# Single-core raw Bass implementation of the whole two-layer model: short convolution, stick-breaking attention and the PEER expert layers, with manual semaphores

A Trainium2 kernel in raw Bass, reviewed for correctness before it was run.

## The reference

~~~python
import jax, jax.numpy as jnp
from jax import lax
import numpy as np
D_MODEL = 1024
BATCH = 1
SEQ = 256
DEPTH = 2
N_A_LAYERS = DEPTH // 2
N_B_LAYERS = DEPTH - N_A_LAYERS
CONV_WIDTH = 3
SB_HEADS = 16
SB_HEAD_DIM = D_MODEL // SB_HEADS
Q_BLOCK = 128
PEER_HEADS = 8
PEER_N_KEYS = 128
PEER_N_EXPERTS = PEER_N_KEYS * PEER_N_KEYS
PEER_KEY_DIM = 128
PEER_QUERY_DIM = 2 * PEER_KEY_DIM
PEER_TOPK = 16
TOKEN_CHUNK = 128
RMS_EPS = 1e-6
kernel_name = "yoco_shortconv_stickbreaking_peer"
def rmsnorm(x, g):
    xf = x.astype(jnp.float32)
    y = xf * lax.rsqrt(jnp.mean(xf * xf, axis=-1, keepdims=True) + RMS_EPS)
    return (y * g.astype(jnp.float32)).astype(x.dtype)
def short_conv_mixer(xn, w_in, conv_k, w_out):
    L = xn.shape[1]
    b_gate, c_gate, h = jnp.split(xn @ w_in, 3, axis=-1)
    u = c_gate * h
    up = jnp.pad(u, ((0, 0), (CONV_WIDTH - 1, 0), (0, 0)))
    conv = up[:, 0:L] * conv_k[0]
    for i in range(1, CONV_WIDTH):
        conv = conv + up[:, i:i + L] * conv_k[i]
    return (b_gate * conv) @ w_out
def stick_breaking_attention(q, k, v):
    B, S, H, Dh = q.shape
    nb = S // Q_BLOCK
    scale = Dh ** -0.5
    q_blocks = q.reshape(B, nb, Q_BLOCK, H, Dh).transpose(1, 0, 3, 2, 4)
    k_pos = jnp.arange(S)
    def one_block(args):
        q_blk, blk = args
        z = jnp.einsum('bhqd,bhkd->bhqk', q_blk, k).astype(jnp.float32) * scale
        q_pos = blk * Q_BLOCK + jnp.arange(Q_BLOCK)
        causal = k_pos[None, :] < q_pos[:, None]
        log_not = jnp.where(causal, jax.nn.log_sigmoid(-z), 0.0)
        after = lax.cumsum(log_not, axis=3, reverse=True) - log_not
        w = jnp.where(causal, jnp.exp(jax.nn.log_sigmoid(z) + after), 0.0)
        return jnp.einsum('bhqk,bhkd->bhqd', w.astype(v.dtype), v)
    out = lax.map(one_block, (q_blocks, jnp.arange(nb)))
    return out.transpose(1, 0, 3, 2, 4).reshape(B, S, H * Dh)
def peer_ffn(xn, w_query, subkeys, u_tbl, v_tbl):
    B, S, D = xn.shape
    tok = xn.reshape(-1, TOKEN_CHUNK, D)
    def one_chunk(xc):
        C = xc.shape[0]
        q = (xc @ w_query).reshape(C, PEER_HEADS, 2, PEER_KEY_DIM)
        s = jnp.einsum('chpd,hpnd->chpn', q, subkeys).astype(jnp.float32)
        s1, i1 = lax.top_k(s[:, :, 0], PEER_TOPK)
        s2, i2 = lax.top_k(s[:, :, 1], PEER_TOPK)
        cand = (s1[..., :, None] + s2[..., None, :]).reshape(C, PEER_HEADS, PEER_TOPK * PEER_TOPK)
        top_s, top_c = lax.top_k(cand, PEER_TOPK)
        idx = (jnp.take_along_axis(i1, top_c // PEER_TOPK, axis=-1) * PEER_N_KEYS
               + jnp.take_along_axis(i2, top_c % PEER_TOPK, axis=-1))
        gate = jax.nn.softmax(top_s, axis=-1)
        act = jax.nn.gelu(jnp.einsum('chkd,cd->chk', u_tbl[idx], xc).astype(jnp.float32), approximate=False)
        coef = (gate * act).astype(xc.dtype)
        return jnp.einsum('chk,chkd->cd', coef, v_tbl[idx])
    return lax.map(one_chunk, tok).reshape(B, S, D)
def setup_inputs(seed: int = 0) -> dict:
    key = jax.random.key(seed)
    ks = jax.random.split(key, 16)
    D = D_MODEL
    f32 = jnp.float32
    nrm = lambda k, shape, s: jax.random.normal(k, shape, f32) * s
    return {
        "x": nrm(ks[0], (BATCH, SEQ, D), 1.0),
        "norm_mix": 1.0 + nrm(ks[1], (DEPTH, D), 0.02),
        "norm_ffn": 1.0 + nrm(ks[2], (DEPTH, D), 0.02),
        "conv_w_in": nrm(ks[3], (N_A_LAYERS, D, 3 * D), D ** -0.5),
        "conv_kernel": nrm(ks[4], (N_A_LAYERS, CONV_WIDTH, D), CONV_WIDTH ** -0.5),
        "conv_w_out": nrm(ks[5], (N_A_LAYERS, D, D), D ** -0.5),
        "norm_kv": 1.0 + nrm(ks[6], (D,), 0.02),
        "w_kv": nrm(ks[7], (D, 2 * SB_HEADS * SB_HEAD_DIM), D ** -0.5),
        "attn_w_q": nrm(ks[8], (N_B_LAYERS, D, SB_HEADS * SB_HEAD_DIM), D ** -0.5),
        "attn_w_o": nrm(ks[9], (N_B_LAYERS, SB_HEADS * SB_HEAD_DIM, D), D ** -0.5),
        "peer_w_query": nrm(ks[10], (DEPTH, D, PEER_HEADS * PEER_QUERY_DIM), D ** -0.5),
        "peer_subkeys": nrm(ks[11], (DEPTH, PEER_HEADS, 2, PEER_N_KEYS, PEER_KEY_DIM), PEER_KEY_DIM ** -0.5),
        "peer_u": nrm(ks[12], (DEPTH, PEER_N_EXPERTS, D), D ** -0.5),
        "peer_v": nrm(ks[13], (DEPTH, PEER_N_EXPERTS, D), PEER_HEADS ** -0.5),
        "norm_final": 1.0 + nrm(ks[14], (D,), 0.02),
    }
def reference(x, norm_mix, norm_ffn, conv_w_in, conv_kernel, conv_w_out, norm_kv, w_kv,
              attn_w_q, attn_w_o, peer_w_query, peer_subkeys, peer_u, peer_v, norm_final):
    B, S, D = x.shape
    h = x
    k_shared = None
    v_shared = None
    for layer in range(DEPTH):
        xn = rmsnorm(h, norm_mix[layer])
        if layer < N_A_LAYERS:
            h = h + short_conv_mixer(xn, conv_w_in[layer], conv_kernel[layer], conv_w_out[layer])
        else:
            j = layer - N_A_LAYERS
            q = (xn @ attn_w_q[j]).reshape(B, S, SB_HEADS, SB_HEAD_DIM)
            h = h + stick_breaking_attention(q, k_shared, v_shared) @ attn_w_o[j]
        h = h + peer_ffn(rmsnorm(h, norm_ffn[layer]), peer_w_query[layer], peer_subkeys[layer],
                         peer_u[layer], peer_v[layer])
        if layer == N_A_LAYERS - 1:
            k_flat, v_flat = jnp.split(rmsnorm(h, norm_kv) @ w_kv, 2, axis=-1)
            k_shared = k_flat.reshape(B, S, SB_HEADS, SB_HEAD_DIM).transpose(0, 2, 1, 3)
            v_shared = v_flat.reshape(B, S, SB_HEADS, SB_HEAD_DIM).transpose(0, 2, 1, 3)
    return rmsnorm(h, norm_final)
_drawn_inputs = setup_inputs
def setup_inputs(seed=0):
    import zlib
    import numpy as np
    out = dict(_drawn_inputs(seed))
    spreads = {}
    factors = {'norm_kv': 3.89, 'norm_final': 2.877}
    for name, (base, spread) in spreads.items():
        noise = np.random.default_rng([zlib.crc32(name.encode()), seed]).standard_normal(out[name].shape)
        drawn = base * np.exp(spread * noise) if base else spread * noise
        out[name] = __import__('jax').numpy.asarray(drawn.astype(out[name].dtype))
    for name, factor in factors.items():
        out[name] = (out[name] * factor).astype(out[name].dtype)
    return out
~~~

## The kernel

A first version; none has passed the check yet.

The kernel runs both layers in fp32 on one core, with the five engines synchronised by hand. Weights stream through a four-slot ring, and expert rows are gathered by indirect DMA into slots that also hold the dense-phase temporaries. Attention keeps keys on partitions and builds the log weights in PSUM: scaled logits first, then triangular matmuls that add the negated suffix sums of softplus on top. The expert layer pipelines top-16 search, row dot products, gating and diagonal-matmul accumulation over 32 head-chunks.

~~~python
from contextlib import ExitStack
import concourse.bass as bass
from concourse import mybir
F32 = mybir.dt.float32
U32 = mybir.dt.uint32
ALU = mybir.AluOpType
ACT = mybir.ActivationFunctionType
AX_X = mybir.AxisListType.X
P = 128
EPS = 1e-6
FOUND = -3.0e38
MASKED = -1.0e4
COLS = 256
W_RING = 4
U_SLOTS = 8
V_SLOTS = 16
GROUP = 8
def trunk(nc, x, norm_mix, norm_ffn, conv_w_in, conv_kernel, conv_w_out, norm_kv, w_kv,
          attn_w_q, attn_w_o, peer_w_query, peer_subkeys, peer_u, peer_v, norm_final, out):
    _, T, D = x.shape
    LAYERS, HEADS, _, KEYS, KD = peer_subkeys.shape
    EXPERTS = peer_u.shape[1]
    TAPS = conv_kernel.shape[1]
    CH = T // P
    KT = D // P
    TOPK = 16
    DH = 64
    PAIRS = D // (2 * DH)
    NH = CH * HEADS
    GROUPS = TOPK // GROUP
    assert (CH, KEYS, KD, COLS) == (2, P, P, 2 * P) and GROUPS == 2 and D == PAIRS * P and KT == PAIRS
    assert U_SLOTS == GROUP and V_SLOTS == TOPK and TAPS == 3 and LAYERS == 2
    blocks = []
    for j in range(D // COLS):
        blocks += [(conv_w_in[0], part * D + j * COLS, by) for part, by in ((2, "act"), (1, "dve"), (0, "dve"))]
    CONV = 0
    W_OUT = len(blocks)
    blocks += [(conv_w_out[0], j * COLS, "dve") for j in range(D // COLS)]
    QUERY = [len(blocks), 0]
    blocks += [(peer_w_query[0], j * COLS, "act") for j in range(HEADS)]
    W_K = len(blocks)
    blocks += [(w_kv, j * COLS, "act") for j in range(D // COLS)]
    W_V = len(blocks)
    blocks += [(w_kv, D + j * COLS, "act") for j in range(D // COLS)]
    W_Q = len(blocks)
    blocks += [(attn_w_q[0], j * COLS, "act") for j in range(D // COLS)]
    W_O = len(blocks)
    blocks += [(attn_w_o[0], j * COLS, "dve") for j in range(D // COLS)]
    QUERY[1] = len(blocks)
    blocks += [(peer_w_query[1], j * COLS, "act") for j in range(HEADS)]
    readers = [b[2] for b in blocks]
    fills = []
    def reserve(n, by):
        fills.extend([by] * n)
        return len(fills) - n
    SUBKEY_FILL = {0: reserve(2 * HEADS // 4, "act")}
    VECTOR_FILL = reserve(1, "act")
    NORM_FILL, SCORE_FILL = {}, {}
    NORM_FILL["mix0"] = reserve(2 * CH, "dve")
    NORM_FILL["ffn0"] = reserve(2 * CH, "act")
    SCORE_FILL[0] = reserve(HEADS, "act")
    SUBKEY_FILL[1] = reserve(2 * HEADS // 4, "act")
    NORM_FILL["kv"] = reserve(2 * CH, "dve")
    HEAD_FILL = reserve(PAIRS, "act")
    NORM_FILL["ffn1"] = reserve(2 * CH, "act")
    SCORE_FILL[1] = reserve(HEADS, "act")
    NORMS = ["mix0", "ffn0", "kv", "ffn1", "final"]
    def nth(by_list, n):
        return by_list[:n + 1].count(by_list[n])
    with ExitStack() as ctx:
        def sb(name, shape, dt=F32):
            return ctx.enter_context(nc.sbuf_tensor(name, shape, dt))
        def sem(name):
            return ctx.enter_context(nc.semaphore(name))
        ident = sb("ident", [P, P])
        keep = sb("keep", [P, P])
        hide = sb("hide", [P, 3 * P])
        later = sb("later", [P, P])
        minus1 = sb("minus1", [P, P])
        iota = sb("iota", [P, TOPK], U32)
        vec_rows = sb("vec_rows", [48, P])
        vecs = sb("vecs", [P, 48])
        gains = sb("gains", [P, 3, D])
        h = sb("h", [P, CH, D])
        xn = sb("xn", [P, CH, D])
        xT = sb("xT", [P, KT, T])
        stat = sb("stat", [P, 6, CH])
        wring = sb("wring", [P, W_RING, KT, COLS])
        subT = sb("subT", [P, 2 * HEADS, KEYS])
        queryT = sb("queryT", [P, 2, 2, T])
        scores = sb("scores", [P, NH, 2 * KEYS])
        srch = sb("srch", [P, 2 * KEYS])
        srch2 = sb("srch2", [P, 2 * KEYS])
        side_v = sb("side_v", [P, 2, TOPK])
        side_i = sb("side_i", [P, 2, TOPK], U32)
        cand = sb("cand", [P, TOPK * TOPK])
        cand2 = sb("cand2", [P, TOPK * TOPK])
        cand_i = sb("cand_i", [P, TOPK], U32)
        digit = sb("digit", [P, 2, TOPK], U32)
        pick = sb("pick", [P, 2, TOPK, TOPK])
        picked = sb("picked", [P, 2, TOPK])
        expert_f = sb("expert_f", [P, TOPK])
        expert = [sb(f"expert{b}", [P, TOPK], U32) for b in range(2)]
        top = [sb(f"top{b}", [P, TOPK]) for b in range(2)]
        negmax = sb("negmax", [P, 2])
        gate = [sb(f"gate{b}", [P, TOPK]) for b in range(2)]
        gate_sum = sb("gate_sum", [P, 2])
        gate_inv = sb("gate_inv", [P, 2])
        dots = [sb(f"dots{b}", [P, TOPK]) for b in range(2)]
        gelu = [sb(f"gelu{b}", [P, TOPK]) for b in range(2)]
        coef = [sb(f"coef{b}", [P, TOPK]) for b in range(2)]
        diag = sb("diag", [P, GROUP, P])
        rows = sb("rows", [P, U_SLOTS + V_SLOTS, D])
        u_row = [rows[:, j, :] for j in range(U_SLOTS)]
        v_row = [rows[:, U_SLOTS + j, :] for j in range(V_SLOTS)]
        flat = rows[:, :, :].rearrange("p s d -> p (s d)")
        place = [0]
        def carve(*dims):
            n = 1
            for d in dims:
                n *= d
            a = flat[:, place[0]:place[0] + n]
            place[0] += n
            names = "abcd"[:len(dims)]
            return a.rearrange(f"p ({' '.join(names)}) -> p {' '.join(names)}", **dict(zip(names, dims)))
        sub_rows = [carve(2 * HEADS, KD)]
        conv_h = carve(2, 2, T)
        conv_u = carve(2, 2, T + TAPS - 1)
        conv_y = carve(2, 2, T)
        gatedT = carve(KT, T)
        place[0] = 0
        kvT = carve(KT, T)
        mixT = carve(KT, T)
        keyT = carve(KT, T)
        qryT = carve(KT, T)
        value = carve(CH, D)
        headT = carve(KT, T)
        soft = carve(2, 2, 3 * P)
        notlog = carve(2, 2, 3 * P)
        sub_rows.append(carve(2 * HEADS, KD))
        assert place[0] <= (U_SLOTS + V_SLOTS) * D
        sums = ctx.enter_context(nc.psum_tensor("sums", [P, 4, 512], F32))
        block_ps = ctx.enter_context(nc.psum_tensor("block_ps", [P, 2, 512], F32))
        side = ctx.enter_context(nc.psum_tensor("side", [P, 2, 512], F32))
        x_loaded, vec_loaded, sub_loaded, gain_loaded = map(sem, ("x_loaded", "vec_loaded", "sub_loaded", "gain_loaded"))
        consts = sem("consts")
        w_landed = [sem(f"w_landed{j}") for j in range(W_RING)]
        u_landed = [sem(f"u_landed{j}") for j in range(U_SLOTS)]
        v_landed = [sem(f"v_landed{j}") for j in range(V_SLOTS)]
        block_done = sem("block_done")
        block_read = {"act": sem("block_read_by_act"), "dve": sem("block_read_by_dve")}
        side_done = sem("side_done")
        side_read = {"act": sem("side_read_by_act"), "dve": sem("side_read_by_dve")}
        dve_step = sem("dve_step")
        act_step = sem("act_step")
        squares = sem("squares")
        means = sem("means")
        estimates = sem("estimates")
        normed = sem("normed")
        expert_ready = sem("expert_ready")
        top_ready = sem("top_ready")
        gate_done = sem("gate_done")
        slot_clear = sem("slot_clear")
        dot_done = sem("dot_done")
        gelu_done = sem("gelu_done")
        coef_ready = sem("coef_ready")
        diag_ready = sem("diag_ready")
        v_used = sem("v_used")
        head_added = sem("head_added")
        z_ready = sem("z_ready")
        log_done = sem("log_done")
        soft_ready = sem("soft_ready")
        expo_ready = sem("expo_ready")
        expo_read = sem("expo_read")
        weight_ready = sem("weight_ready")
        stored = sem("stored")
        block = ctx.enter_context(nc.Block())
        def wait_block_read(eng, m):
            eng.wait_ge(block_read[readers[m]], nth(readers, m))
        def wait_side_read(eng, n):
            eng.wait_ge(side_read[fills[n]], nth(fills, n))
        def input_of(norm):
            if norm == "mix0":
                return x_loaded, 16
            if norm in ("ffn0", "ffn1"):
                m = (W_OUT if norm == "ffn0" else W_O) + D // COLS - 1
                return block_read["dve"], nth(readers, m)
            return head_added, NH * (1 if norm == "kv" else 2)
        @block.sync
        def _(sp):
            for m, (w, col, _) in enumerate(blocks):
                if m >= W_RING:
                    sp.wait_ge(block_done, m - W_RING + 1)
                sp.dma_start(wring[:, m % W_RING],
                             w.rearrange("(k p) n -> p k n", p=P)[:, :, col:col + COLS]).then_inc(w_landed[m % W_RING], 16)
            for c in range(CH):
                sp.wait_ge(normed, CH * (len(NORMS) - 1) + c + 1)
                sp.dma_start(out[0, c * P:(c + 1) * P, :], xn[:, c, :]).then_inc(stored, 16)
            sp.wait_ge(stored, 16 * CH)
        @block.gpsimd
        def _(pool):
            nc.gpsimd.memset(ident[:], 0.0).then_inc(consts, 1)
            nc.gpsimd.memset(keep[:], 1.0).then_inc(consts, 1)
            nc.gpsimd.memset(hide[:], 0.0).then_inc(consts, 1)
            nc.gpsimd.memset(later[:], -1.0).then_inc(consts, 1)
            nc.gpsimd.memset(minus1[:], -1.0).then_inc(consts, 1)
            nc.gpsimd.iota(iota[:], pattern=[[1, TOPK]], base=0, channel_multiplier=0).then_inc(consts, 1)
            pool.wait_ge(consts, 6)
            nc.gpsimd.affine_select(out=ident[:], in_=ident[:], compare_op=ALU.not_equal, fill=1.0, base=0,
                                    pattern=[[-1, P]], channel_multiplier=1).then_inc(consts, 1)
            nc.gpsimd.affine_select(out=keep[:], in_=keep[:], compare_op=ALU.is_gt, fill=0.0, base=0,
                                    pattern=[[1, P]], channel_multiplier=-1).then_inc(consts, 1)
            for b in (0, 2):
                at = hide[:, b * P:(b + 1) * P]
                nc.gpsimd.affine_select(out=at, in_=at, compare_op=ALU.is_gt, fill=MASKED, base=0,
                                        pattern=[[1, P]], channel_multiplier=-1).then_inc(consts, 1)
            nc.gpsimd.affine_select(out=later[:], in_=later[:], compare_op=ALU.is_ge, fill=0.0, base=0,
                                    pattern=[[-1, P]], channel_multiplier=1).then_inc(consts, 1)
            u_table = peer_u.rearrange("l e d -> (l e) d")
            v_table = peer_v.rearrange("l e d -> (l e) d")
            def gather_pair(layer, i):
                for b in range(2):
                    n = NH * layer + 2 * i + b
                    pool.wait_ge(expert_ready, n + 1)
                    pool.sem_inc(slot_clear, 1)
                    for g in range(GROUPS):
                        for j in range(GROUP):
                            if not (isinstance(n, int) and n == 0 and g == 0):
                                pool.wait_ge(dot_done, GROUP * (GROUPS * n + g - 1) + j + 1)
                                pool.sem_inc(slot_clear, 1)
                            k = g * GROUP + j
                            pool.indirect_dma_start(
                                u_row[j], None, u_table,
                                bass.IndirectOffsetOnAxis(ap=expert[b][:, k:k + 1], axis=0)).then_inc(u_landed[j], 16)
                        for j in range(GROUP):
                            k = g * GROUP + j
                            if not (isinstance(n, int) and n == 0):
                                pool.wait_ge(v_used, TOPK * (n - 1) + k + 1)
                                pool.sem_inc(slot_clear, 1)
                            pool.indirect_dma_start(
                                v_row[k], None, v_table,
                                bass.IndirectOffsetOnAxis(ap=expert[b][:, k:k + 1], axis=0)).then_inc(v_landed[k], 16)
            for layer in range(LAYERS):
                gather_pair(layer, 0)
                with pool.Fori(1, NH // 2) as i:
                    gather_pair(layer, i)
        @block.tensor
        def _(pe):
            def take_side(n):
                if n >= 2:
                    wait_side_read(pe, n - 2)
                return side[:, n % 2, :]
            def take_block(m):
                pe.wait_ge(w_landed[m % W_RING], 16 * (m // W_RING + 1))
                if m >= 2:
                    wait_block_read(pe, m - 2)
                return wring[:, m % W_RING], block_ps[:, m % 2, :]
            def to_features(m, xt):
                w, bank = take_block(m)
                for s in range(2):
                    for k in range(KT):
                        last = nc.tensor.matmul(bank[:, s * T:(s + 1) * T], w[:, k, s * P:(s + 1) * P], xt[:, k, :],
                                                start=(k == 0), stop=(k == KT - 1))
                last.then_inc(block_done, 1)
            def to_tokens(m, xt):
                w, bank = take_block(m)
                for c in range(CH):
                    for k in range(KT):
                        last = nc.tensor.matmul(bank[:, c * COLS:(c + 1) * COLS], xt[:, k, c * P:(c + 1) * P], w[:, k, :],
                                                start=(k == 0), stop=(k == KT - 1))
                last.then_inc(block_done, 1)
            def transpose_norm(norm):
                for c in range(CH):
                    pe.wait_ge(normed, CH * NORMS.index(norm) + c + 1)
                    for half in range(2):
                        n = NORM_FILL[norm] + 2 * c + half
                        bank = take_side(n)
                        for q in range(4):
                            k = 4 * half + q
                            last = nc.tensor.transpose(bank[:, q * P:(q + 1) * P], xn[:, c, k * P:(k + 1) * P], ident[:])
                        last.then_inc(side_done, 1)
            def score_heads(layer, norm):
                wait_side_read(pe, NORM_FILL[norm] + 2 * CH - 1)
                def score(hd):
                    wait_block_read(pe, QUERY[layer] + hd)
                    bank = take_side(SCORE_FILL[layer] + hd)
                    for c in range(CH):
                        for p in range(2):
                            last = nc.tensor.matmul(bank[:, (2 * c + p) * P:(2 * c + p + 1) * P],
                                                    queryT[:, hd % 2, p, c * P:(c + 1) * P],
                                                    subT[:, 2 * hd + p, :], start=True, stop=True)
                    last.then_inc(side_done, 1)
                for hd in range(HEADS):
                    to_features(QUERY[layer] + hd, xT)
                    if hd >= 1:
                        score(hd - 1)
                score(HEADS - 1)
            def combine_pair(layer, i):
                for b in range(2):
                    n = NH * layer + 2 * i + b
                    if not (isinstance(n, int) and n < 2):
                        pe.wait_ge(head_added, n - 1)
                    for k in range(TOPK):
                        pe.wait_ge(diag_ready, TOPK * n + k + 1)
                        pe.wait_ge(v_landed[k], 16 * (n + 1))
                        for half in range(2):
                            last = nc.tensor.matmul(sums[:, 2 * b + half, :], diag[:, k % GROUP, :],
                                                    v_row[k][:, half * 512:(half + 1) * 512],
                                                    start=(k == 0), stop=(k == TOPK - 1))
                        last.then_inc(v_used, 1)
            def transpose_subkeys(layer):
                pe.wait_ge(sub_loaded, 16 * (layer + 1))
                for n in range(2 * HEADS // 4):
                    bank = take_side(SUBKEY_FILL[layer] + n)
                    for q in range(4):
                        last = nc.tensor.transpose(bank[:, q * P:(q + 1) * P], sub_rows[layer][:, 4 * n + q, :], ident[:])
                    last.then_inc(side_done, 1)
            pe.wait_ge(consts, 11)
            transpose_subkeys(0)
            pe.wait_ge(vec_loaded, 48)
            bank = take_side(VECTOR_FILL)
            nc.tensor.transpose(bank[:, 0:48], vec_rows[:, :], ident[0:48, 0:48]).then_inc(side_done, 1)
            transpose_norm("mix0")
            wait_side_read(pe, NORM_FILL["mix0"] + 2 * CH - 1)
            for m in range(CONV, W_OUT):
                to_features(m, xT)
            wait_block_read(pe, W_OUT - 1)
            for m in range(W_OUT, W_OUT + D // COLS):
                to_tokens(m, gatedT)
            transpose_norm("ffn0")
            score_heads(0, "ffn0")
            combine_pair(0, 0)
            with pe.Fori(1, NH // 2) as i:
                combine_pair(0, i)
            transpose_subkeys(1)
            transpose_norm("kv")
            wait_side_read(pe, NORM_FILL["kv"] + 2 * CH - 1)
            for m in range(W_K, W_V):
                to_features(m, kvT)
            for m in range(W_V, W_Q):
                to_tokens(m, kvT)
            for m in range(W_Q, W_O):
                to_features(m, mixT)
            wait_block_read(pe, W_O - 1)
            def logits(hp):
                if hp >= 2:
                    pe.wait_ge(expo_read, hp - 1)
                for e in range(2):
                    r = slice(e * DH, (e + 1) * DH)
                    bank = sums[:, 2 * (hp % 2) + e, :]
                    nc.tensor.matmul(bank[:, 0:T], keyT[r, hp, 0:P], qryT[r, hp, :], start=True, stop=True,
                                     skip_group_check=True)
                    last = nc.tensor.matmul(bank[:, T:T + P], keyT[r, hp, P:T], qryT[r, hp, P:T], start=True, stop=True,
                                            skip_group_check=True)
                last.then_inc(z_ready, 1)
            def exponents(hp):
                pe.wait_ge(soft_ready, hp + 1)
                for e in range(2):
                    bank, s = sums[:, 2 * (hp % 2) + e, :], notlog[:, hp % 2, e, :]
                    nc.tensor.matmul(bank[:, 0:T], later[:], s[:, 0:T], start=False, stop=True, skip_group_check=True)
                    nc.tensor.matmul(bank[:, P:T], minus1[:], s[:, T:T + P], start=False, stop=True, skip_group_check=True)
                    last = nc.tensor.matmul(bank[:, T:T + P], later[:], s[:, T:T + P], start=False, stop=True,
                                            skip_group_check=True)
                last.then_inc(expo_ready, 1)
            def heads_out(hp):
                pe.wait_ge(weight_ready, hp + 1)
                bank = take_side(HEAD_FILL + hp)
                for e in range(2):
                    o, w = bank[e * DH:(e + 1) * DH, :], soft[:, hp % 2, e, :]
                    v = value[:, :, (2 * hp + e) * DH:(2 * hp + e + 1) * DH]
                    nc.tensor.matmul(o[:, 0:T], v[:, 0, :], w[:, 0:T], start=True, stop=False, skip_group_check=True)
                    last = nc.tensor.matmul(o[:, P:T], v[:, 1, :], w[:, T:T + P], start=False, stop=True,
                                            skip_group_check=True)
                last.then_inc(side_done, 1)
            logits(0)
            logits(1)
            exponents(0)
            for hp in range(PAIRS):
                if hp + 2 < PAIRS:
                    logits(hp + 2)
                if hp + 1 < PAIRS:
                    exponents(hp + 1)
                heads_out(hp)
            wait_side_read(pe, HEAD_FILL + PAIRS - 1)
            for m in range(W_O, W_O + D // COLS):
                to_tokens(m, headT)
            transpose_norm("ffn1")
            score_heads(1, "ffn1")
            combine_pair(1, 0)
            with pe.Fori(1, NH // 2) as i:
                combine_pair(1, i)
        @block.scalar
        def _(act):
            act.dma_start(h[:, :, :], x[0].rearrange("(c p) d -> p c d", p=P)).then_inc(x_loaded, 16)
            def load_subkeys(layer):
                act.dma_start(sub_rows[layer], peer_subkeys[layer].rearrange("h s n d -> n (h s) d")).then_inc(sub_loaded, 16)
            load_subkeys(0)
            act.dma_start(vec_rows[0:2 * KT, :], norm_mix.rearrange("l (k p) -> (l k) p", p=P)).then_inc(vec_loaded, 16)
            act.dma_start(vec_rows[2 * KT:3 * KT, :], norm_kv.rearrange("(k p) -> k p", p=P)).then_inc(vec_loaded, 16)
            act.dma_start(vec_rows[3 * KT:6 * KT, :], conv_kernel[0].rearrange("t (k p) -> (t k) p", p=P)).then_inc(vec_loaded, 16)
            for n, g in enumerate((norm_ffn[0], norm_ffn[1], norm_final)):
                act.dma_start(gains[:, n, :], g.partition_broadcast(P)).then_inc(gain_loaded, 16)
            steps = [0]
            def own(ins):
                ins.then_inc(act_step, 1)
                steps[0] += 1
                act.wait_ge(act_step, steps[0])
            def read_side(n, dst, src=None):
                act.wait_ge(side_done, n + 1)
                nc.scalar.activation(dst, side[:, n % 2, :] if src is None else src, ACT.Copy).then_inc(side_read["act"], 1)
            def read_block(m, dst, src, scale=1.0):
                act.wait_ge(block_done, m + 1)
                nc.scalar.activation(dst, src, ACT.Copy, scale=scale).then_inc(block_read["act"], 1)
            def norm_sums(norm):
                s = NORMS.index(norm)
                act.wait_ge(*input_of(norm))
                for c in range(CH):
                    nc.scalar.activation(xn[:, c, :], h[:, c, :], ACT.Square, accum_out=stat[:, 0, c:c + 1]).then_inc(squares, 1)
                act.wait_ge(means, s + 1)
                own(nc.scalar.activation(stat[:, 2, :], stat[:, 1, :], ACT.Ln))
                nc.scalar.activation(stat[:, 3, :], stat[:, 2, :], ACT.Exp, scale=-0.5).then_inc(estimates, 1)
            def turned_subkeys(layer):
                for j in range(2 * HEADS // 4):
                    n = SUBKEY_FILL[layer] + j
                    read_side(n, subT[:, 4 * j:4 * j + 4, :], side[:, n % 2, :].rearrange("p (k t) -> p k t", t=P))
            def turned_norm(norm):
                for c in range(CH):
                    for half in range(2):
                        n = NORM_FILL[norm] + 2 * c + half
                        read_side(n, xT[:, 4 * half:4 * half + 4, c * P:(c + 1) * P],
                                  side[:, n % 2, :].rearrange("p (k t) -> p k t", t=P))
            def score_heads(layer):
                def score(hd):
                    n = SCORE_FILL[layer] + hd
                    read_side(n, scores[:, hd:hd + HEADS + 1:HEADS, :], side[:, n % 2, :].rearrange("p (c k) -> p c k", c=CH))
                for hd in range(HEADS):
                    m = QUERY[layer] + hd
                    if hd >= 2:
                        act.wait_ge(side_done, SCORE_FILL[layer] + hd - 1)
                    read_block(m, queryT[:, hd % 2], block_ps[:, m % 2, :].rearrange("p (s t) -> p s t", s=2))
                    if hd >= 1:
                        score(hd - 1)
                score(HEADS - 1)
            def gates(n, b):
                act.wait_ge(top_ready, n + 1)
                nc.scalar.activation(gate[b][:], top[b][:], ACT.Exp, bias=negmax[:, b:b + 1],
                                     accum_out=gate_sum[:, b:b + 1]).then_inc(gate_done, 1)
            def weigh_pair(layer, i, last=False):
                for b in range(2):
                    n = NH * layer + 2 * i + b
                    for g in range(GROUPS):
                        ks = slice(g * GROUP, (g + 1) * GROUP)
                        act.wait_ge(dot_done, TOPK * n + GROUP * (g + 1))
                        nc.scalar.activation(gelu[b][:, ks], dots[b][:, ks], ACT.Gelu).then_inc(gelu_done, 1)
                        act.wait_ge(coef_ready, GROUPS * n + g + 1)
                        for j in range(GROUP):
                            k = g * GROUP + j
                            if not (isinstance(n, int) and n == 0 and g == 0):
                                act.wait_ge(v_used, TOPK * n + k - GROUP + 1)
                            nc.scalar.activation(diag[:, j, :], ident[:], ACT.Copy, scale=coef[b][:, k:k + 1]).then_inc(diag_ready, 1)
                        if g == 0 and not (last and b == 1):
                            gates(n + 1, 1 - b)
            def weigh(layer):
                gates(NH * layer, 0)
                weigh_pair(layer, 0)
                with act.Fori(1, NH // 2 - 1) as i:
                    weigh_pair(layer, i)
                weigh_pair(layer, NH // 2 - 1, last=True)
            act.wait_ge(consts, 11)
            norm_sums("mix0")
            turned_subkeys(0)
            read_side(VECTOR_FILL, vecs[:, :], side[:, VECTOR_FILL % 2, 0:48])
            for j in range(D // COLS):
                m = CONV + 3 * j
                if j >= 2:
                    wait_block_read(act, CONV + 3 * (j - 2) + 1)
                read_block(m, conv_h[:, j % 2], block_ps[:, m % 2, :].rearrange("p (s t) -> p s t", s=2))
            norm_sums("ffn0")
            turned_norm("ffn0")
            score_heads(0)
            weigh(0)
            act.wait_ge(*input_of("kv"))
            load_subkeys(1)
            norm_sums("kv")
            turned_subkeys(1)
            for j in range(D // COLS):
                m = W_K + j
                read_block(m, keyT[:, 2 * j:2 * j + 2, :], block_ps[:, m % 2, :].rearrange("p (s t) -> p s t", s=2))
            for j in range(D // COLS):
                m = W_V + j
                read_block(m, value[:, :, j * COLS:(j + 1) * COLS], block_ps[:, m % 2, :].rearrange("p (c n) -> p c n", c=CH))
            for j in range(D // COLS):
                m = W_Q + j
                read_block(m, qryT[:, 2 * j:2 * j + 2, :], block_ps[:, m % 2, :].rearrange("p (s t) -> p s t", s=2),
                           scale=float(DH) ** -0.5)
            def logs(hp):
                act.wait_ge(z_ready, hp + 1)
                if hp >= 2:
                    act.wait_ge(side_done, HEAD_FILL + hp - 1)
                s = soft[:, hp % 2]
                own(nc.scalar.activation(s, sums[:, 2 * (hp % 2):2 * (hp % 2) + 2, 0:3 * P], ACT.Abs))
                own(nc.scalar.activation(s, s, ACT.Exp, scale=-1.0))
                nc.scalar.activation(s, s, ACT.Ln, bias=1.0).then_inc(log_done, 1)
            logs(0)
            logs(1)
            for hp in range(PAIRS):
                act.wait_ge(expo_read, hp + 1)
                nc.scalar.activation(soft[:, hp % 2], soft[:, hp % 2], ACT.Exp).then_inc(weight_ready, 1)
                if hp + 2 < PAIRS:
                    logs(hp + 2)
                n = HEAD_FILL + hp
                read_side(n, headT[:, hp, :], side[:, n % 2, 0:T])
            norm_sums("ffn1")
            turned_norm("ffn1")
            score_heads(1)
            weigh(1)
            norm_sums("final")
        @block.vector
        def _(dve):
            done = [0]
            def mark(ins):
                ins.then_inc(dve_step, 1)
                done[0] = done[0] + 1
                return done[0]
            def need(value):
                dve.wait_ge(dve_step, value)
            def norm_stream(norm):
                s = NORMS.index(norm)
                mean, y, r, t = stat[:, 1, :], stat[:, 3, :], stat[:, 4, :], stat[:, 5, :]
                dve.wait_ge(squares, CH * (s + 1))
                nc.vector.tensor_scalar(mean, stat[:, 0, :], 1.0 / D, EPS, ALU.mult, ALU.add).then_inc(means, 1)
                dve.wait_ge(estimates, s + 1)
                need(mark(nc.vector.tensor_tensor(t, y, y, ALU.mult)))
                need(mark(nc.vector.tensor_tensor(t, t, mean, ALU.mult)))
                need(mark(nc.vector.tensor_scalar(t, t, -0.5, 1.5, ALU.mult, ALU.add)))
                need(mark(nc.vector.tensor_tensor(r, y, t, ALU.mult)))
                row = {"ffn0": 0, "ffn1": 1, "final": 2}.get(norm)
                if norm == "ffn0":
                    dve.wait_ge(gain_loaded, 48)
                for c in range(CH):
                    if row is None:
                        nc.vector.tensor_scalar(xn[:, c, :], h[:, c, :], r[:, c:c + 1], None, ALU.mult).then_inc(normed, 1)
                    else:
                        nc.vector.scalar_tensor_tensor(out=xn[:, c, :], in0=h[:, c, :], scalar=r[:, c:c + 1],
                                                       in1=gains[:, row, :], op0=ALU.mult, op1=ALU.mult).then_inc(normed, 1)
            def turned_norm(norm, outs):
                for c in range(CH):
                    for half in range(2):
                        n = NORM_FILL[norm] + 2 * c + half
                        dve.wait_ge(side_done, n + 1)
                        for t, (dst, col) in enumerate(outs):
                            g = vecs[:, col + 4 * half:col + 4 * half + 4].unsqueeze(2).to_broadcast([P, 4, P])
                            ins = nc.vector.tensor_tensor(dst[:, 4 * half:4 * half + 4, c * P:(c + 1) * P],
                                                          side[:, n % 2, :].rearrange("p (k t) -> p k t", t=P), g, ALU.mult)
                            if t == len(outs) - 1:
                                ins.then_inc(side_read["dve"], 1)
            def add_blocks(m0):
                for j in range(D // COLS):
                    m = m0 + j
                    dve.wait_ge(block_done, m + 1)
                    at = h[:, :, j * COLS:(j + 1) * COLS]
                    nc.vector.tensor_tensor(at, block_ps[:, m % 2, :].rearrange("p (c n) -> p c n", c=CH), at,
                                            ALU.add).then_inc(block_read["dve"], 1)
            def top16(values, indices, src, scratch, start):
                need(start)
                a = mark(nc.vector.max(values[:, 0:8], src))
                need(a)
                r = mark(nc.vector.match_replace(scratch, values[:, 0:8], src, FOUND))
                mark(nc.vector.max_index(indices[:, 0:8], values[:, 0:8], src))
                need(r)
                b = mark(nc.vector.max(values[:, 8:16], scratch))
                need(b)
                return mark(nc.vector.max_index(indices[:, 8:16], values[:, 8:16], scratch))
            def find_experts(n, at, b, layer):
                s = mark(nc.vector.tensor_copy(srch[:], scores[:, bass.ds(at, 1), :].rearrange("p a k -> p (a k)")))
                for p in range(2):
                    e = top16(side_v[:, p, :], side_i[:, p, :], srch[:, p * KEYS:(p + 1) * KEYS],
                              srch2[:, p * KEYS:(p + 1) * KEYS], s)
                need(e)
                c = mark(nc.vector.tensor_tensor(cand[:].rearrange("p (a b) -> p a b", b=TOPK),
                                                 side_v[:, 0, :].unsqueeze(2).to_broadcast([P, TOPK, TOPK]),
                                                 side_v[:, 1, :].unsqueeze(1).to_broadcast([P, TOPK, TOPK]), ALU.add))
                e = top16(top[b][:], cand_i[:], cand[:], cand2[:], c)
                need(e)
                nc.vector.tensor_scalar(negmax[:, b:b + 1], top[b][:, 0:1], -1.0, None, ALU.mult).then_inc(top_ready, 1)
                mark(nc.vector.tensor_scalar(digit[:, 0, :], cand_i[:], 4, None, ALU.logical_shift_right))
                d = mark(nc.vector.tensor_scalar(digit[:, 1, :], cand_i[:], TOPK - 1, None, ALU.bitwise_and))
                need(d)
                d = mark(nc.vector.tensor_tensor(pick[:].rearrange("p a k j -> p (a k) j"),
                                                 digit[:].rearrange("p a k -> p (a k)").unsqueeze(2).to_broadcast([P, 2 * TOPK, TOPK]),
                                                 iota[:].unsqueeze(1).to_broadcast([P, 2 * TOPK, TOPK]), ALU.is_equal))
                need(d)
                d = mark(nc.vector.tensor_tensor(pick[:], pick[:],
                                                 side_i[:].unsqueeze(2).to_broadcast([P, 2, TOPK, TOPK]), ALU.mult))
                need(d)
                d = mark(nc.vector.tensor_reduce(picked[:].rearrange("p a k -> p (a k)"),
                                                 pick[:].rearrange("p a k j -> p (a k) j"), AX_X, ALU.add))
                need(d)
                d = mark(nc.vector.scalar_tensor_tensor(out=expert_f[:], in0=picked[:, 0, :], scalar=float(KEYS),
                                                        in1=picked[:, 1, :], op0=ALU.mult, op1=ALU.add))
                need(d)
                nc.vector.tensor_scalar(expert[b][:], expert_f[:], float(layer * EXPERTS), None, ALU.add).then_inc(expert_ready, 1)
            def dot_group(n, chunk, b, g):
                for j in range(GROUP):
                    k = g * GROUP + j
                    dve.wait_ge(u_landed[j], 16 * (GROUPS * n + g + 1))
                    nc.vector.scalar_tensor_tensor(out=u_row[j], in0=u_row[j], scalar=1.0,
                                                   in1=xn[:, bass.ds(chunk, 1), :].rearrange("p c d -> p (c d)"),
                                                   op0=ALU.mult, op1=ALU.mult,
                                                   accum_out=dots[b][:, k:k + 1]).then_inc(dot_done, 1)
            def add_head(n, chunk, b):
                dve.wait_ge(v_used, TOPK * (n + 1))
                at = h[:, bass.ds(chunk, 1), :].rearrange("p c d -> p (c d)")
                nc.vector.tensor_tensor(at, sums[:, 2 * b:2 * b + 2, :].rearrange("p a d -> p (a d)"), at,
                                        ALU.add).then_inc(head_added, 1)
            def coefficients(n, b, g):
                dve.wait_ge(gelu_done, GROUPS * n + g + 1)
                if g == 0:
                    dve.wait_ge(gate_done, n + 1)
                    need(mark(nc.vector.reciprocal(gate_inv[:, b:b + 1], gate_sum[:, b:b + 1])))
                ks = slice(g * GROUP, (g + 1) * GROUP)
                nc.vector.scalar_tensor_tensor(out=coef[b][:, ks], in0=gelu[b][:, ks], scalar=gate_inv[:, b:b + 1],
                                               in1=gate[b][:, ks], op0=ALU.mult, op1=ALU.mult).then_inc(coef_ready, 1)
            def expert_pair(layer, i, last=False):
                for b in range(2):
                    at = 2 * i + b
                    n = NH * layer + at
                    chunk = i // (HEADS // 2)
                    first = isinstance(i, int) and i == 0
                    dot_group(n, chunk, b, 0)
                    if not (first and b == 0):
                        add_head(n - 1, (2 * i - 1) // HEADS if b == 0 else chunk, 1 - b)
                    if not (last and b == 1):
                        if first:
                            wait_side_read(dve, SCORE_FILL[layer] + at + 1)
                        find_experts(n + 1, at + 1, 1 - b, layer)
                    coefficients(n, b, 0)
                    dot_group(n, chunk, b, 1)
                    coefficients(n, b, 1)
            def experts(layer):
                wait_side_read(dve, SCORE_FILL[layer])
                find_experts(NH * layer, 0, 0, layer)
                before = done[0]
                expert_pair(layer, 0)
                per = done[0] - before
                wait_side_read(dve, SCORE_FILL[layer] + HEADS - 1)
                start, rounds = done[0], NH // 2 - 2
                with dve.Fori(1, 1 + rounds) as i:
                    done[0] = start - per + per * i
                    expert_pair(layer, i)
                done[0] = start + per * rounds
                expert_pair(layer, NH // 2 - 1, last=True)
                add_head(NH * layer + NH - 1, CH - 1, 1)
            for b in range(2):
                mark(nc.vector.memset(conv_u[:, b, :, 0:TAPS - 1], 0.0))
            norm_stream("mix0")
            wait_side_read(dve, VECTOR_FILL)
            turned_norm("mix0", [(xT, 0)])
            for j in range(D // COLS):
                m_h, m_c, m_b = (CONV + 3 * j + t for t in range(3))
                u, y = conv_u[:, j % 2], conv_y[:, j % 2]
                banks = {m: block_ps[:, m % 2, :].rearrange("p (s t) -> p s t", s=2) for m in (m_c, m_b)}
                wait_block_read(dve, m_h)
                dve.wait_ge(block_done, m_c + 1)
                nc.vector.tensor_tensor(u[:, :, TAPS - 1:], banks[m_c], conv_h[:, j % 2], ALU.mult).then_inc(block_read["dve"], 1)
                wait_block_read(dve, m_c)
                tap = lambda i, s: vecs[:, (3 + i) * KT + 2 * j + s:(3 + i) * KT + 2 * j + s + 1]
                for i in range(TAPS):
                    for s in range(2):
                        src = u[:, s, i:i + T]
                        if i == 0:
                            e = mark(nc.vector.tensor_scalar(y[:, s, :], src, tap(i, s), None, ALU.mult))
                        else:
                            need(e_of[s])
                            e = mark(nc.vector.scalar_tensor_tensor(out=y[:, s, :], in0=src, scalar=tap(i, s), in1=y[:, s, :],
                                                                    op0=ALU.mult, op1=ALU.add))
                        if i == 0 and s == 0:
                            e_of = [0, 0]
                        e_of[s] = e
                need(e)
                dve.wait_ge(block_done, m_b + 1)
                nc.vector.tensor_tensor(gatedT[:, 2 * j:2 * j + 2, :], banks[m_b], y, ALU.mult).then_inc(block_read["dve"], 1)
            add_blocks(W_OUT)
            norm_stream("ffn0")
            experts(0)
            norm_stream("kv")
            turned_norm("kv", [(kvT, 2 * KT), (mixT, KT)])
            def banks_of(hp):
                return sums[:, 2 * (hp % 2):2 * (hp % 2) + 2, 0:3 * P]
            def softplus(hp):
                dve.wait_ge(log_done, hp + 1)
                s = notlog[:, hp % 2]
                need(mark(nc.vector.scalar_tensor_tensor(out=s, in0=banks_of(hp), scalar=0.0, in1=soft[:, hp % 2],
                                                         op0=ALU.max, op1=ALU.add)))
                for e in range(2):
                    d = s[:, e, :].rearrange("p (b t) -> p b t", t=P)[:, 0:3:2, :]
                    ins = nc.vector.tensor_tensor(d, d, keep[:].unsqueeze(1).to_broadcast([P, 2, P]), ALU.mult)
                ins.then_inc(soft_ready, 1)
            def exponent(hp):
                dve.wait_ge(expo_ready, hp + 1)
                nc.vector.scalar_tensor_tensor(out=soft[:, hp % 2], in0=banks_of(hp), scalar=0.0,
                                               in1=hide[:].unsqueeze(1).to_broadcast([P, 2, 3 * P]),
                                               op0=ALU.min, op1=ALU.add).then_inc(expo_read, 1)
            softplus(0)
            for hp in range(PAIRS):
                if hp + 1 < PAIRS:
                    softplus(hp + 1)
                exponent(hp)
            add_blocks(W_O)
            norm_stream("ffn1")
            experts(1)
            norm_stream("final")
_INS = ["x", "norm_mix", "norm_ffn", "conv_w_in", "conv_kernel", "conv_w_out", "norm_kv", "w_kv", "attn_w_q",
        "attn_w_o", "peer_w_query", "peer_subkeys", "peer_u", "peer_v", "norm_final"]
def kernel(**inputs):
    import numpy as _np
    import concourse.bacc as _bacc
    from concourse import mybir as _mybir
    from concourse.bass_utils import run_bass_kernel_spmd as _run
    nc = _bacc.Bacc("TRN2", target_bir_lowering=False, num_devices=1)
    arrays, args = {}, []
    for name in _INS:
        a = _np.ascontiguousarray(inputs[name])
        arrays[f"in_{name}"] = a
        args.append(nc.dram_tensor(f"in_{name}", a.shape, _mybir.dt.from_np(a.dtype), kind="ExternalInput").ap())
    shape = inputs["x"].shape
    args.append(nc.dram_tensor("out_stream", shape, _mybir.dt.float32, kind="ExternalOutput").ap())
    trunk(nc, *args)
    r = _run(nc, [arrays], core_ids=[0])
    return r.results[0]["out_stream"]
~~~

## The check

The check is the build for the chip, then a run in the instruction-level simulator with its race detector on. The run must end, and the outputs must be finite and agree with the reference within bounds. The ways it can end:

A. it passes
B. a data race: two accesses to the same memory (SBUF, PSUM or DRAM) that nothing orders, a PSUM bank conflict among them
C. a semaphore race: a wait that different increments can meet, or an increment or clear that is not ordered with a wait and can change what the wait sees
D. deadlock or hang: instructions wait on each other for ever, whether the build finds the cycle, the simulator stops, or the run times out
E. NaN or inf turns up in an output or on the way
F. wrong values: finite, but they differ from the reference by more than the check allows
G. a read of memory that was never written or still holds another tile's data, or an access out of bounds
H. the build refuses the kernel: no space, an operand or instruction that the hardware rules do not allow, or a check of the builder such as low-precision accumulation
I. the chip stops the program with an error

## The review, before the run

**Weight ring and `block_ps`.** SP refills a slot after `block_done` reaches `m - W_RING + 1`, so PE has finished with the previous block. Bank reuse waits on the reader of block m-2, through one semaphore per reading engine. The reader counts from `nth` agree with the conv order h, c, b. Safe.

**`side`.** There are 49 fills in program order, and each waits for the read of fill n-2. `queryT` reuse waits `side_done >= SCORE_FILL + hd - 1`, which is score hd-2. Safe.

**Expert pipeline.**
- `u_landed[j]` receives two gathers per n, and the wait is `16 * (GROUPS * n + g + 1)`. `v_landed[k]` receives one, and the wait is `16 * (n + 1)`.
- Diag slot reuse waits `TOPK * n + k - GROUP + 1`, which is the previous user of that slot.
- The `sums` pair waits `head_added >= n - 1`, which is the addition of n-2.
- `expert[1-b]` is rewritten after `add_head(n-1)`, so all of that head's gathers have landed.
- `gates(n+1)` needs `find_experts(n+1)`, which DVE issues before `coefficients(n, b, 0)`. No cycle was found.

**`dve_step` in the loop.** A search makes 23 marks and a reciprocal 1, so a pair makes 48. Pair 0 and the loop pairs agree, and `start - per + per * i` is exact. Dynamic indices stay at 14 or below of 16.

**Overlays in `rows`.** `load_subkeys(1)` and the later dense writes follow `head_added` 16, which follows `v_used` 256. Layer 1 gathers follow `expert_ready` 17, after `headT` has been consumed. Safe.

**Space.** The SBUF tensors total 212,680 bytes per partition before padding, against about 212,992 usable. It is tight but appears to fit. PSUM uses exactly 8 banks.

**Numerics outside attention.** The RMS Newton step, conv taps, softmax and index decoding (`128 * i1 + i2 + layer * 16384`) match the reference and are exact where they must be.

**Attention ordering.** `z_ready`, `log_done`, `soft_ready`, `expo_ready`, `expo_read` and `weight_ready` form a consistent two-deep ring. ACT, DVE and PE never touch one bank at once. `later` (-1 where k' >= k), `minus1`, `keep` and `hide` have the right orientation.

**Attention accumulation: the least trusted place.** `logits` puts two results in one 2 KiB bank. The first is `bank[:, 0:T]` with `start=True`. The second is `bank[:, T:T + P]`, again `start=True`.

The Trainium skill's PSUM page says a starting matmul clears the written bits of the whole bank over the quadrants it writes, leaving the data alone. Both outputs cover 128 partitions, so all four quadrants are affected. After the second matmul, columns 0 to 255 still hold z, but their bits are clear. Only columns 256 to 383 have bits set.

ACT (`ACT.Abs`) and DVE (`softplus`) therefore still read correct z values. `exponents` then runs `matmul(bank[:, 0:T], later[:], s[:, 0:T], start=False, ...)`. With clear bits this overwrites instead of adding, so z is lost for key block 0 against all 256 queries. The following `minus1` matmul accumulates on columns 128 to 255, whose bits were just set. Columns 256 to 383 accumulate onto z correctly.

For keys 0 to 127 the weight becomes exp(-suffix softplus) instead of exp(z - suffix softplus). `norm_kv` carries a factor of 3.89, so z has a standard deviation near 3.9 and the missing factor exp(z) is large. Queries 0 to 127 see only this key block, so their attention is wholly wrong in all 16 heads. `min(., 0)` keeps everything finite. `skip_group_check=True` on these matmuls removes the group check, and no ordering is broken, so the race detector has nothing to flag.

`heads_out` uses the correct form: one `start=True` per 64-partition half, then `start=False` on a subset of columns. `score_heads` repeats `start=True` within a bank but never accumulates afterwards.

The remaining doubt is whether the simulator clears bits bank-wide, plus the tight SBUF total.

Chances: A 11%, B 5%, C 2%, D 3%, E 2%, F 68%, G 2%, H 6%, I 1%.

Forecast: F

## The result

The version gave wrong values.

~~~text
output 0 (1, 256, 1024): relative error 8.038e-01 (under 2e-2 is asked for); farthest at (0, 26, 802): -8.801015853881836 for 8.00583267211914
~~~

## The repair

A later version passed the same check. Against the failing version:

~~~diff
--- before.py
+++ after.py
@@ -161,6 +161,7 @@
         top_ready = sem("top_ready")
         gate_done = sem("gate_done")
         slot_clear = sem("slot_clear")
+        search_clear = sem("search_clear")
         dot_done = sem("dot_done")
         gelu_done = sem("gelu_done")
         coef_ready = sem("coef_ready")
@@ -350,7 +351,7 @@
                     bank = sums[:, 2 * (hp % 2) + e, :]
                     nc.tensor.matmul(bank[:, 0:T], keyT[r, hp, 0:P], qryT[r, hp, :], start=True, stop=True,
                                      skip_group_check=True)
-                    last = nc.tensor.matmul(bank[:, T:T + P], keyT[r, hp, P:T], qryT[r, hp, P:T], start=True, stop=True,
+                    last = nc.tensor.matmul(bank[:, T:T + P], keyT[r, hp, P:T], qryT[r, hp, P:T], start=False, stop=True,
                                             skip_group_check=True)
                 last.then_inc(z_ready, 1)
             def exponents(hp):
@@ -524,6 +525,10 @@
                 return done[0]
             def need(value):
                 dve.wait_ge(dve_step, value)
+            def need_apart(value):
+                need(value)
+                if not isinstance(value, int):
+                    dve.sem_inc(search_clear, 1)
             def norm_stream(norm):
                 s = NORMS.index(norm)
                 mean, y, r, t = stat[:, 1, :], stat[:, 3, :], stat[:, 4, :], stat[:, 5, :]
@@ -562,14 +567,14 @@
                     nc.vector.tensor_tensor(at, block_ps[:, m % 2, :].rearrange("p (c n) -> p c n", c=CH), at,
                                             ALU.add).then_inc(block_read["dve"], 1)
             def top16(values, indices, src, scratch, start):
-                need(start)
+                need_apart(start)
                 a = mark(nc.vector.max(values[:, 0:8], src))
-                need(a)
+                need_apart(a)
                 r = mark(nc.vector.match_replace(scratch, values[:, 0:8], src, FOUND))
                 mark(nc.vector.max_index(indices[:, 0:8], values[:, 0:8], src))
-                need(r)
+                need_apart(r)
                 b = mark(nc.vector.max(values[:, 8:16], scratch))
-                need(b)
+                need_apart(b)
                 return mark(nc.vector.max_index(indices[:, 8:16], values[:, 8:16], scratch))
             def find_experts(n, at, b, layer):
                 s = mark(nc.vector.tensor_copy(srch[:], scores[:, bass.ds(at, 1), :].rearrange("p a k -> p (a k)")))
~~~

## Which parts matter

Each of these was run through the same check:

- only the part of the repair at lines 164 to 164 (from `dot_done = sem("dot_done")`) of the failing version: gave wrong values, as before
- only the part of the repair at lines 353 to 353 (from `last = nc.tensor.matmul(bank[:, T:T + P], keyT[r, hp, P:T], qryT[r, hp`) of the failing version: passed the check

## Why

**The lines at fault.** In `logits`, each head puts two results into one bank of `sums`. `bank[:, 0:T]` takes key block 0 against all 256 queries. `bank[:, T:T + P]` takes key block 1 against queries 128 to 255. Both matmuls carry `start=True`. The bank is 512 fp32 columns, or 2 KiB, and both outputs span 128 partitions.

The Trainium skill's PSUM page states that a matmul opening a group clears the written bits of the whole bank, over the quadrants it writes, and leaves the data in place. Per bank, the order of events is:

1. The first matmul writes z to columns 0 to 255 and sets their bits.
2. The second matmul clears the bits of all 512 columns, then writes and sets columns 256 to 383. Columns 0 to 255 keep their data with clear bits.
3. ACT (`ACT.Abs`) and DVE (`softplus`) read plain data, so softplus comes out right and nothing looks wrong yet.
4. In `exponents`, `matmul(bank[:, 0:T], later[:], s[:, 0:T], start=False, ...)` meets clear bits. It overwrites z and sets the bits.
5. The `minus1` matmul adds onto columns 128 to 255 as intended. The last `later` matmul adds onto z in columns 256 to 383, where the bits had stayed set.

The reference weight is exp(z minus the sum of softplus(z) over this key and the later visible ones). For keys 0 to 127 the kernel computes it without z. Every value is still finite, because the exponent is at most 0.

Queries 1 to 127 see only key block 0, so their weights on every key they see are computed wrongly. Query 0 sees no key, and `hide` zeroes its weights in either version. Queries 128 to 255 are wrong on their first 128 keys. `norm_kv` carries a factor of 3.89, so the missing exp(z) is mostly far from 1.

The tool reports a relative error of 8.038e-01, farthest at `(0, 26, 802)`. Token 26 lies in the first query block. That fits this account but would not prove it alone.

**What the repair does.** The second logits matmul becomes `start=False`. The first matmul has already cleared the written bits of columns 256 to 383, so the second overwrites whatever the bank's earlier use left there and sets the bits. It disturbs nothing in columns 0 to 255. Every `start=False` matmul in `exponents` then finds its bits set and adds onto z.

This is a cure. The accumulated numbers change, and `skip_group_check=True` stands in both versions, so no check was relaxed. Applied alone, this one line passed.

**What has nothing to do with it.** The declaration `search_clear = sem("search_clear")`, applied alone, left the values wrong. The `need_apart` helper and its uses in `top16` were not run alone. The pass without them shows that this check does not need them. They add `dve.sem_inc(search_clear, 1)` after a wait whose value is not a plain integer, and no printed line waits on `search_clear`.

**Not settled.** No run compared values per query, per head or after the attention alone, and the size 8.038e-01 was not derived. Layer 1 chooses its experts from the damaged `h`, which could enlarge the error, but no run separates that share. What `need_apart` is for is not shown.

## On a chip

It would do harm on a chip: the Trainium skill's PSUM page reports, as measured on trn2, that a second group-opening matmul in the same bank and quadrants makes the first group's next matmul overwrite instead of add, with no error raised. This fault would not stop the kernel, and its attention weights would be wrong; no run on a chip is shown.

## The review in hindsight

The review was right in both letter and cause. The deciding step was to follow the written bits separately from the data: "After the second matmul, columns 0 to 255 still hold z, but their bits are clear." From there it took each `start=False` matmul of `exponents` column range by column range and found which would overwrite and which would add.

It also contrasted the harmless uses. `score_heads` repeats `start=True` in one bank but never accumulates afterwards, and `heads_out` opens once per partition half and continues with `start=False`. One of its two remaining doubts, whether the simulator clears bits across the bank, is answered by the run in which that single flag was changed and the check passed.

One statement is slightly too broad: "Queries 0 to 127 see only this key block, so their attention is wholly wrong in all 16 heads". The mask is strict, so query 0 sees no key and its attention is zero in both versions. Of queries 0 to 127, the wrong range is 1 to 127.

## What to carry to other kernels

When several matmul groups share a PSUM bank and quadrant, check that none opens with `start=True` while an earlier group there still has additions to come; on trn2 a later group can instead begin with `start=False` on columns of its own whose written bits are clear. Track the written bits apart from the data: plain reads between the two steps can look correct while the next `start=False` matmul overwrites. Where `skip_group_check=True` is set, work out by hand for each column range whether every `start=False` matmul will add or overwrite.
